# A change to a kernel

A Trainium2 kernel in Tile. Each change is traced through the code before it is run; then its result is given, and at the end why.

## The inputs

From the reference program:

~~~python
D_MODEL = 2048
BATCH = 1
SEQ = 512
DEPTH = 1
CHUNK = 64
D_MIX = D_MODEL
D_CONV = D_MIX // 2
CONV_GROUPS = 8
CONV_WIDTH = 3
D_GLA_V = D_MIX - D_CONV
GLA_HEADS = 4
GLA_DV = D_GLA_V // GLA_HEADS
GLA_DK = GLA_DV // 2
D_GLA_K = GLA_HEADS * GLA_DK
GATE_RANK = 16
GATE_NORMALIZER = 16.0
D_FF = 4 * D_MODEL
EPS = 1e-6
IN_SIZES = (D_CONV, D_CONV, D_CONV, D_GLA_K, D_GLA_K, D_GLA_V, D_GLA_V, GATE_RANK)
D_IN = sum(IN_SIZES)
kernel_name = "hymba_conv_gla_sqrelu_block"
_drawn_inputs = setup_inputs
def setup_inputs(seed: int = 0) -> dict:
    key = jax.random.key(seed)
    ks = jax.random.split(key, 14)
    f32 = jnp.float32
    nrm = lambda k, shape, s: jax.random.normal(k, shape, f32) * s
    gain = lambda k, shape: 1.0 + 0.02 * jax.random.normal(k, shape, f32)
    return {
        "x": jax.random.normal(ks[0], (BATCH, SEQ, D_MODEL), f32),
        "norm1_g": gain(ks[1], (DEPTH, D_MODEL)),
        "w_in": nrm(ks[2], (DEPTH, D_MODEL, D_IN), D_MODEL ** -0.5),
        "w_gate_up": nrm(ks[3], (DEPTH, GATE_RANK, D_GLA_K), GATE_RANK ** -0.5),
        "b_gate": nrm(ks[4], (DEPTH, D_GLA_K), 0.1),
        "conv_w": nrm(ks[5], (DEPTH, D_CONV, CONV_WIDTH), CONV_WIDTH ** -0.5),
        "conv_norm_g": gain(ks[6], (DEPTH, D_CONV)),
        "gla_norm_g": gain(ks[7], (DEPTH, GLA_DV)),
        "w_out": nrm(ks[8], (DEPTH, D_MIX, D_MODEL), D_MIX ** -0.5),
        "norm2_g": gain(ks[9], (DEPTH, D_MODEL)),
        "w_ff1": nrm(ks[10], (DEPTH, D_MODEL, D_FF), D_MODEL ** -0.5),
        "w_ff2": nrm(ks[11], (DEPTH, D_FF, D_MODEL), D_FF ** -0.5),
        "norm_f_g": gain(ks[12], (D_MODEL,)),
    }
def setup_inputs(seed=0):
    import zlib
    import numpy as np
    out = dict(_drawn_inputs(seed))
    spreads = {}
    factors = {'b_gate': 3.608,
     'conv_norm_g': 4.672,
     'gla_norm_g': 7.89,
     'norm2_g': 3.511,
     'norm_f_g': 2.913}
    for name, (base, spread) in spreads.items():
        noise = np.random.default_rng([zlib.crc32(name.encode()), seed]).standard_normal(out[name].shape)
        drawn = base * np.exp(spread * noise) if base else spread * noise
        out[name] = __import__('jax').numpy.asarray(drawn.astype(out[name].dtype))
    for name, factor in factors.items():
        out[name] = (out[name] * factor).astype(out[name].dtype)
    return out
~~~

## The kernel

This version passes the check below. Parts that the changes do not touch are left out, as marked.

~~~python
from contextlib import ExitStack, nullcontext
import concourse.bass as bass
import concourse.tile as tile
from concourse import mybir
from concourse.masks import make_identity
from concourse._compat import with_exitstack
F32 = mybir.dt.float32
F32R = mybir.dt.float32r
AF = mybir.ActivationFunctionType
ALU = mybir.AluOpType
PSUM = bass.MemoryType.PSUM
P = 128
SEQ = 512
D = 2048
NT = SEQ // P
KT = D // P
D_CONV = 1024
NG = 8
HEADS = 4
DK = 128
DV = 256
CHUNK = 64
NCHUNK = SEQ // CHUNK
RANK = 16
D_FF = 4 * D
EPS = 1e-6
UNIT = 1056
HALF = SEQ // 2
NPAIR = D_FF // (2 * P)
# ... lines 30 to 36 stand in the diff
    ctx, tc, x, x_t, w_low, w_v, w_pairs, w_feat, w_gate, conv_w, conv_g, g1, g2, gla_g, gf,
    w_out, w_out_tail, w_ff1, w_ff2, w_ff2_short, w_ff2_last, out,
):
    nc = tc.nc
    V, S, T, G = nc.vector, nc.scalar, nc.tensor, nc.gpsimd
    const = ctx.enter_context(tc.tile_pool(name="const", bufs=1))
    act = ctx.enter_context(tc.tile_pool(name="act", bufs=1))
    wp = ctx.enter_context(tc.tile_pool(name="wp", bufs=2))
    front = ctx.enter_context(ExitStack())
    ps = front.enter_context(tc.tile_pool(name="ps", bufs=1, space=PSUM))
    def bank(name, tag="mm"):
        return ps.tile([P, 512], F32, name=name, tag=tag, bufs={"mm": 4, "aux": 2, "one": 2}[tag])
# ... lines 49 to 51 left out
    def unit(src, n, name, pieces=1, before=None):
        raw = wp.tile([P, UNIT], F32, name=f"raw_{name}", tag="raw", bufs=RAWS)
        hi = wp.tile([P, UNIT], F32R, name=f"hi_{name}", tag="hi", bufs=3)
        lo = wp.tile([P, UNIT], F32R, name=f"lo_{name}", tag="lo", bufs=3)
        m = n // pieces
        for p in range(pieces):
            c = slice(p * m, (p + 1) * m)
            if before:
                before(p)
            nc.sync.dma_start(raw[:, c], src[:, c])
            last_cast[0] = S.copy(hi[:, c], raw[:, c])
            V.tensor_tensor(out=lo[:, c], in0=raw[:, c], in1=hi[:, c].bitcast(F32), op=ALU.subtract)
        return hi, lo
    def mm3(dst, l, r, start, stop):
        T.matmul(dst, l[0], r[0], start=start, stop=False)
        T.matmul(dst, l[0], r[1], start=False, stop=False)
        T.matmul(dst, l[1], r[0], start=False, stop=stop)
# ... lines 69 to 71 left out
    def parts(name, kt):
        if kt % 2 == 0 or (name, kt // 2) not in pair_tiles:
            pair_tiles[name, kt // 2] = [
                slot(f"{name}{p}_{kt // 2}", kt // 2 + 8 * n, [P, 2, SEQ]) for n, p in enumerate("hl")
            ]
        return [t[:, kt % 2, :] for t in pair_tiles[name, kt // 2]]
    def split_scaled(src, g, name, kt):
        hi, lo = parts(name, kt)
        S.activation(hi, src, AF.Copy, scale=g)
        V.scalar_tensor_tensor(out=lo, in0=src, scalar=g, in1=hi.bitcast(F32), op0=ALU.mult, op1=ALU.subtract)
        return hi, lo
    def split(src, name, kt, into=None):
        hi, lo = into or parts(name, kt)
        S.copy(hi, src)
        V.tensor_tensor(out=lo, in0=src, in1=hi.bitcast(F32), op=ALU.subtract)
        return hi, lo
    def rsqrt_of(dst, a, pool, name):
# ... lines 89 to 98 stand in the diff
        V.scalar_tensor_tensor(out=t, in0=dst, scalar=-0.5, in1=dst, op0=ALU.mult, op1=ALU.mult)
        V.tensor_tensor(out=t, in0=t, in1=a, op=ALU.mult)
        V.scalar_tensor_tensor(out=dst, in0=t, scalar=1.5, in1=dst, op0=ALU.add, op1=ALU.mult)
    def sum_parts(dst, w, hl):
        T.matmul(dst, w, hl[0], start=True, stop=False)
        T.matmul(dst, w, hl[1], start=False, stop=True)
    def mean_eps(a, ss, n):
        V.tensor_scalar(out=a, in0=ss, scalar1=1.0 / n, scalar2=EPS, op0=ALU.mult, op1=ALU.add)
# ... lines 107 to 110 left out
    S.activation(warm, warm, AF.Copy, scale=warm)
# ... lines 112 to 114 left out
    cgt = const_tile("cgt", [P, NG])
    cwt = const_tile("cwt", [P, 3 * NG])
    for t, s in ((g2t, g2), (cgt, conv_g), (cwt, conv_w)):
# ... lines 118 to 121 left out
    r1 = const_tile("r1", [P, NT])
    r1b = const_tile("r1b", [P, SEQ])
    onesg = const_tile("onesg", [P, P])
    V.memset(onesg, 1.0 / P)
    onesr = const_tile("onesr", [P, P], F32R)
    S.copy(onesr, onesg)
    later = const_tile("later", [P, P])
    V.memset(later, 1.0 / 16.0)
    G.affine_select(
        out=later, in_=later, pattern=[[-1, P]], compare_op=ALU.is_gt, fill=0.0,
        base=0, channel_multiplier=1,
    )
    V.memset(later[CHUNK:, :CHUNK], 0.0)
# ... lines 135 to 138 left out
    V.memset(block[:CHUNK, 0:1], 1.0 / 16.0)
    V.memset(block[CHUNK:, 1:2], 1.0 / 16.0)
    def feature_major(wsrc, src, name, hook=None):
        b = bank(f"fm_{name}")
        for kt in range(KT):
            if kt % 8 == 0:
                h, l = unit(wsrc[:, kt * P : (kt + 8) * P], 1024, f"{name}_{kt}")
            c = slice(kt % 8 * P, (kt % 8 + 1) * P)
            mm3(b, (h[:, c], l[:, c]), src[kt], kt == 0, kt == KT - 1)
            if hook:
                hook(kt)
        return b
    def token_major(src, wsrc, w0, nunit, ncol, ktu, name, put, hook=None, before=None, ready=(), ahead=None):
        bs = [bank(f"tm_{name}{i}") for i in range(NT)]
        last = nunit * ktu - 1
        for j in range(nunit):
            if j < len(ready):
                h, l = ready[j]
            else:
                h, l = unit(wsrc[w0 + j], ktu * ncol, f"{name}_{j}", *((2, before) if before and j == 0 else ()))
            for i in range(NT):
                t = slice(i * P, (i + 1) * P)
                for m in range(ktu):
                    kt = j * ktu + m
                    c = slice(m * ncol, (m + 1) * ncol)
                    mm3(bs[i][:, :ncol], (src[kt][0][:, t], src[kt][1][:, t]), (h[:, c], l[:, c]), kt == 0, kt == last)
            if hook:
                hook(j)
        if ahead:
            ahead()
# ... lines 169 to 180 stand in the diff
            hi = wp.tile([P, UNIT], F32R, name=f"hi_{name}", tag="hi", bufs=3)
            lo = wp.tile([P, UNIT], F32R, name=f"lo_{name}", tag="lo", bufs=3)
        else:
            hi, lo = (own.tile([P, n], F32R, name=f"{e}_{name}", tag=f"own{e}") for e in ("hi", "lo"))
        S.copy(hi[:, :n], src)
        V.tensor_tensor(out=lo[:, :n], in0=src, in1=hi[:, :n].bitcast(F32), op=ALU.subtract)
        return hi, lo
    def plus(in0, in1, n, name, into=None):
        w = into
        if w is None:
# ... lines 191 to 198 stand in the diff
                w[1] = plus(b11, b12, n, f"{name}5")
                w["early"] = f == 6
            if f == 6:
                w[3] = plus(w[1], b21, n, f"{name}6", None if w["early"] else w[1])
            if f == 4:
                w[4] = plus(w[3], b22, n, f"{name}4", w[3])
            if f == 7:
                w[7] = plus(b11, b21, n, f"{name}7")
            v = {1: b12, 3: b21, 2: b22, 5: w.get(1), 6: w.get(3), 4: w.get(4), 7: w.get(7)}[f]
            return split_w(v, n, f"{name}{f}", own)
        return parts_of
    keep = front.enter_context(ExitStack())
    kp = keep.enter_context(tc.tile_pool(name="kp", bufs=1))
    kk = kp.tile([P, NT, 512], F32, name="kk", tag="kk")
    alow = kp.tile([P, NT, RANK], F32, name="alow", tag="alow")
    ss1 = kp.tile([P, NT, 2], F32, name="ss1", tag="ss1")
    a1 = kp.tile([P, NT], F32, name="a1", tag="a1")
    r1sq = kp.tile([P, NT], F32, name="r1sq", tag="r1sq")
    def along_free(dst, col, factor, name, pool):
        b = bank(f"{name}_ps", "one")
        d = None
        for i in range(NT + 1):
            if i:
                T.matmul(b[:, (i - 1) * P : i * P], onesg, d, start=True, stop=True)
            if i < NT:
                d = pool.tile([P, P], F32, name=f"{name}_d{i}", tag="diag", bufs=1)
                V.tensor_scalar_mul(d, ident, col[:, i : i + 1])
                yield
        S.activation(dst, b, AF.Copy, scale=factor)
# ... lines 228 to 234 stand in the diff
    banks_taken = [0]
    def next_bank(name):
        tag = ("mm", "mm", "mm", "mm", "aux", "aux", "one", "one")[banks_taken[0] % 8]
        banks_taken[0] += 1
        return bank(name, tag)
    with tc.tile_pool(name="mb", bufs=1) as mb:
        sums.append(mb)
        uforms = [{} for _ in range(KT // 2)]
        xp = [None] * (KT // 2)
        def x_pair(p):
            tag = ("b4", "b4", "w")[p % 3]
            xp[p] = mb.tile([P, 2, SEQ], F32, name=f"xt_{p}", tag=tag, bufs={"b4": 4, "w": 2}[tag])
            return xp[p]
        def load_u(p):
            part = x_pair(p)
            nc.sync.dma_start(part, x_t[:, 2 * p : 2 * p + 2, :])
            for m in range(2):
                S.activation(part[:, m, :], part[:, m, :], AF.Copy, scale=g1t[:, 2 * p + m : 2 * p + m + 1])
                u.append(parts("u", 2 * p + m))
            hi, lo = pair_tiles["u", p]
            S.copy(hi, part)
            V.tensor_tensor(out=lo, in0=part, in1=hi.bitcast(F32), op=ALU.subtract)
        def load_first(kt):
            part = (xp[kt // 2] if kt % 2 else x_pair(kt // 2))[:, kt % 2, :]
            nc.sync.dma_start(part, x_t[:, kt, :])
            S.activation(part, part, AF.Copy, scale=g1t[:, kt : kt + 1])
            u.append(split(part, "u", kt))
        def u_forms(p):
            b = xp[p].rearrange("p a (b c) -> p (a b) c", b=2)
            t75, t63 = (
                mb.tile([P, 2, HALF], F32, name=f"uf{n}_{p}", tag=("q", "t", "x", "v")[p % 2 * 2 + n]) for n in range(2)
            )
            V.tensor_tensor(
                out=t75, in0=b[:, 1:2, :].to_broadcast([P, 2, HALF]), in1=b[:, 0:4:3, :], op=ALU.subtract
            )
            V.tensor_tensor(out=t63[:, 0, :], in0=b[:, 0, :], in1=t75[:, 1, :], op=ALU.subtract)
            V.tensor_tensor(out=t63[:, 1, :], in0=b[:, 2, :], in1=t63[:, 0, :], op=ALU.subtract)
            hi, lo = (mb.tile([P, 4, HALF], F32R, name=f"U{q}{p}", tag=f"U{q}{p}") for q in "hl")
            for n, t in enumerate((t75, t63)):
                S.copy(hi[:, 2 * n : 2 * n + 2, :], t)
                V.tensor_tensor(
                    out=lo[:, 2 * n : 2 * n + 2, :], in0=t, in1=hi[:, 2 * n : 2 * n + 2, :].bitcast(F32),
                    op=ALU.subtract,
# ... lines 278 to 280 left out
            h1, h2 = slice(0, HALF), slice(HALF, SEQ)
            for f, m, c in ((1, 0, h1), (2, 1, h1), (4, 1, h2)):
                uforms[p][f] = [z[:, m, c] for z in pair_tiles["u", p]]
        low = [[next_bank(f"tm_t{n}{i}") for i in range(NT)] for n in range(2)]
        for j in range(4):
# ... lines 286 to 288 left out
            for n in range(2):
                h, l = unit(w_low[4 * n + j], 1056, f"t{n}_{j}", *((4, load_first) if j == n == 0 else ()))
                for i in range(NT):
                    t = slice(i * P, (i + 1) * P)
                    for m in range(4):
                        kt = 4 * j + m
                        c = slice(m * 264, (m + 1) * 264)
                        mm3(
                            low[n][i][:, :264], (u[kt][0][:, t], u[kt][1][:, t]), (h[:, c], l[:, c]),
                            kt == 0, kt == KT - 1,
                        )
            if j:
                u_forms(2 * j - 2)
                u_forms(2 * j - 1)
# ... lines 303 to 310 stand in the diff
            for i in range(NT):
                for c in range(2):
                    xi = mb.tile([P, D // 2], F32, name=f"x_{i}{c}", tag="b4", bufs=4)
                    nc.gpsimd.dma_start(xi, x[i * P : (i + 1) * P, c * (D // 2) : (c + 1) * (D // 2)])
                    S.activation(xi, xi, AF.Square, accum_out=ss1[:, i, c : c + 1])
                    yield
            V.tensor_reduce(out=a1, in_=ss1, op=ALU.add, axis=mybir.AxisListType.X)
            mean_eps(a1, a1, D)
            rsqrt_of(r1, a1, mb, "r1")
            V.tensor_tensor(out=r1sq, in0=r1, in1=r1, op=ALU.mult)
# ... lines 321 to 327 stand in the diff
                V.tensor_tensor(out=t, in0=dst[f].rearrange("p (a b) -> p a b", a=2), in1=in1, op=kind)
                had[name] = t
            def block(f, q, in1, kind):
                t = mb.tile([P, 2, HALF], F32, name=f"c{q}_{n}", tag="b4", bufs=4)
# ... lines 332 to 340 stand in the diff
                        for i in range(2):
                            t = slice(i * P, (i + 1) * P)
                            for e, (l, r) in enumerate(((ah, hi), (ah, lo), (al, hi))):
                                T.matmul(
                                    dst[f][:, i * HALF : (i + 1) * HALF], l[:, t], r[:, c],
                                    start=grp == k == i == e == 0, stop=grp == 1 and k == 3 and e == 2,
                                    skip_group_check=True,
                                )
                    next(steps1, None)
                    if grp == 0:
                        continue
                    if f == 1:
                        had["q"] = mb.tile([P, 2, HALF], F32, name=f"q_{n}", tag="q")
                        S.copy(had["q"], dst[f].rearrange("p (a b) -> p a b", a=2))
                    if f == 6:
                        value(f, "t", had["q"], ALU.subtract)
                    if f == 5:
                        value(f, "x", had["t"], ALU.add)
                    if f == 3:
                        block(f, 0, had["x"], ALU.add)
                    if f == 7:
                        value(f, "v", had["t"], ALU.add)
                        block(f, 2, had["x"], ALU.add)
                    if f == 2:
                        block(f, 1, had["q"], ALU.add)
                    if f == 4:
                        block(f, 3, had["v"], ALU.subtract)
        for n in range(2):
            project_v(n)
        for _ in steps1:
            pass
        def feature_pair(g, name):
            forms = block_forms(w_pairs, 4 * g, 1024, name)
            def product(f, dst, start):
                hi, lo = forms(f)
                for p in range(KT // 2):
                    c = slice(p * P, (p + 1) * P)
                    sh, sl = uforms[p][f]
                    for m, (l, r) in enumerate(((hi, sh), (hi, sl), (lo, sh))):
                        T.matmul(
                            dst[:, :HALF], l[:, c], r, start=start and p == m == 0,
                            stop=p == KT // 2 - 1 and m == 2, skip_group_check=True,
                        )
            def half(tag):
                return mb.tile([P, HALF], F32, name=f"{tag}_{name}", tag=tag)
            ba, bc, bd, bb, be = (next_bank(f"{k}_{name}") for k in "acdbe")
            y = mb.tile([P, 2, SEQ], F32, name=f"y_{name}", tag="b4", bufs=4)
            product(1, ba, True)
            q1 = half("q")
            S.copy(q1, ba[:, :HALF])
            product(5, bc, True)
            q5 = half("x")
            S.copy(q5, bc[:, :HALF])
            product(7, bd, True)
            product(3, bc, False)
            product(6, bb, True)
            u_ = half("t")
            V.tensor_tensor(out=u_, in0=bb[:, :HALF], in1=q1, op=ALU.subtract)
            v_ = half("v")
            V.tensor_tensor(out=v_, in0=bd[:, :HALF], in1=u_, op=ALU.add)
            V.tensor_tensor(out=y[:, 0, :HALF], in0=bc[:, :HALF], in1=u_, op=ALU.add)
            V.tensor_tensor(out=y[:, 0, HALF:], in0=q5, in1=v_, op=ALU.add)
            product(2, ba, False)
            product(4, be, True)
# ... lines 405 to 431 stand in the diff
            b = bank("altr", "aux")
            for i in range(NT):
                T.transpose(b[:96, i * P : (i + 1) * P], al3[:, i, :].bitcast(F32), ident)
            S.copy(alt, b[:96, :])
        mag = wide("mag", "og0")
        ls = wide("ls", "og1")
        def gate_in(i):
            b = bank(f"lg_{i}", "aux")
            T.matmul(b, alt[:, i * P : (i + 1) * P], g3, start=True, stop=True)
            S.activation(mag[:, i, :], b, AF.Abs)
            V.tensor_scalar_min(ls[:, i, :], b, 0.0)
        def gate_log():
            S.activation(mag, mag, AF.Exp, scale=-1.0)
            S.activation(mag, mag, AF.Ln, bias=1.0)
            V.tensor_tensor(out=ls, in0=ls, in1=mag, op=ALU.subtract)
        def gate_decay(i):
            hl = [mix.tile([P, 512], F32R, name=f"ls{p}_{i}", tag=f"{'hc'[i % 2]}{p}") for p in "hl"]
            split(ls[:, i, :], None, None, hl)
            b = bank(f"rc_{i}", "aux")
            sum_parts(b, laterr, hl)
            t = mix.tile([P, 512], F32, name=f"ge_{i}", tag="ha")
            S.activation(t, b, AF.Exp)
            for dst, c in ((kd[1], slice(CHUNK, P)), (kk, slice(0, CHUNK))):
                V.scalar_tensor_tensor(
                    out=dst[c, i, :], in0=kk[c, i, :], scalar=r1sq[c, i : i + 1], in1=t[c],
                    op0=ALU.mult, op1=ALU.mult,
                )
            G.memset(kk[CHUNK:, i, :], 0.0)
            for h in range(HEADS):
                o = h * NCHUNK + 2 * i
                T.matmul(
                    dec_ps[:, o : o + 2], ls[:, i, h * DK : (h + 1) * DK], block,
                    start=True, stop=True, skip_group_check=True,
                )
            if i == NT - 1:
                S.activation(dec, dec_ps[:, : HEADS * NCHUNK], AF.Exp)
        vq = {}
        def load_head(h):
            vv = mix.tile([P, NT, DV], F32, name=f"vv_{h}", tag="vv", bufs=3)
            nc.gpsimd.dma_start(vv, v_keep[h])
            qt = mix.tile([P, SEQ], F32, name=f"q_{h}", tag="q", bufs=3)
            nc.gpsimd.dma_start(qt, q_keep[h // 2][:, h % 2, :])
            vq[h] = vv, qt
        og = []
        def gate_setup():
            V.tensor_tensor(out=r1sb, in0=r1b, in1=r1b, op=ALU.mult)
            V.memset(graw, 0.0)
            for p in (0, 32, 64):
                nc.gpsimd.dma_start(graw[p : p + RANK + 1, :], w_gate)
            load_head(0)
            load_head(1)
            G.memset(kd[1][:CHUNK], 0.0)
            for i in range(NT):
# ... lines 485 to 488 left out
            for p in (0, 32):
                S.copy(al3[:, :, p : p + RANK], alow)
            V.tensor_tensor(
                out=al3[:, :, 64 : 64 + RANK], in0=alow, in1=al3[:, :, 0:RANK].bitcast(F32), op=ALU.subtract
            )
        def gates():
            yield from (None,) * 10
            gate_setup()
            yield from (None,) * 6
            gate_alt()
            yield from along_free(eab, a1, float(P) * EPS, "eab", mix)
            V.tensor_copy(g3, graw)
            V.tensor_tensor(out=g3[32:64], in0=graw[32:64], in1=g3[32:64].bitcast(F32), op=ALU.subtract)
            yield from (None,) * 3
            for i in range(NT):
                gate_in(i)
                yield
            gate_log()
            yield from (None,) * 20
            for i in range(NT):
                gate_decay(i)
                yield from (None,) * 4
            og.extend(wide(f"og_{n}", f"og{n}") for n in range(2))
# ... lines 512 to 522 stand in the diff
                T.matmul(
                    kv[:, :DV], kd[c % 2][:, i, h * DK : (h + 1) * DK], vv[:, i, :],
                    start=True, stop=True,
                )
                st = mix.tile([P, DV], F32, name=f"st_{c}{h}", tag="st", bufs=4)
                if c == 0:
# ... lines 529 to 545 stand in the diff
            V.tensor_tensor(out=sq[0], in0=sq[0], in1=sq[1], op=ALU.add)
            hl = [mix.tile([P, SEQ], F32R, name=f"os{p}_{h}", tag=f"h{p}") for p in "hl"]
            split(sq[0], None, None, hl)
            yield from (None,) * 8
            m = bank(f"om_{h}", "one")
            sum_parts(m, onesr, hl)
            a = mix.tile([P, SEQ], F32, name=f"oa_{h}", tag="ha")
            V.scalar_tensor_tensor(out=a, in0=m, scalar=0.5 / DK, in1=eab, op0=ALU.mult, op1=ALU.add)
            rs = mix.tile([P, SEQ], F32, name=f"ors_{h}", tag="hs1")
            rsqrt_of(rs, a, mix, f"o{h}")
            for d in range(2):
                k = 2 * h + d
                g = og[k // 4][:, k % 4, :]
                t = mix.tile([P, SEQ], F32, name=f"oy_{k}", tag="hs0")
                V.scalar_tensor_tensor(
                    out=t, in0=o[d], scalar=glag[:, d : d + 1], in1=rs, op0=ALU.mult, op1=ALU.mult
                )
# ... lines 563 to 582 stand in the diff
            for k in (1, 2):
# ... lines 584 to 608 stand in the diff
            if kt < 8:
                yt[kt] = split(og[kt // 4][:, kt % 4, :], "y", kt)
            elif kt < 15:
# ... lines 612 to 636 stand in the diff
    a_parts = {q: [tc.dram_tile([4, P, 4, HALF], F32R, name=f"a_{e}{q}") for e in "hl"] for q in range(0, 8, 2)}
    a_last = tc.dram_tile([2, P, 4, HALF], F32, name="a_last")
    c_keep = [[tc.dram_tile([P, 2, HALF], F32, name=f"c_keep{n}{q}") for q in range(4)] for n in range(4)]
    sums.append(ctx.enter_context(tc.tile_pool(name="wt", bufs=1, reuse_waits="tile")))
    hf = ctx.enter_context(tc.tile_pool(name="hf", bufs=1))
    late = ExitStack()
    res = late.enter_context(tc.tile_pool(name="res", bufs=1))
    chunks = [slice(0, 512), slice(512, 1024), slice(1024, 1536), slice(1536, 1792), slice(1792, 2048)]
    xs = [
        [None] * NT for _ in chunks
    ]
    def load_xs(n):
        for i in range(NT):
# ... lines 650 to 659 left out
    ss2 = const_tile("ss2", [P, NT, 5])
    r2 = const_tile("r2", [P, NT])
    wide_forms = {}
    hforms = [{} for _ in range(KT // 2)]
    PLACES = {7: 0, 5: 1, 3: 2, 1: 3, 6: 5, 2: 6, 4: 7}
    h_tiles, summed = {}, set()
    def h_load(p, pool):
        h = h_tiles[p] = pool.tile([P, 8, HALF], F32, name=f"h_{p}", tag="h", bufs=2)
        for e, k0 in ((0, 3), (1, 6)):
            kt = 2 * p + e
            n, k = divmod(kt, 4) if kt < 12 else divmod(kt - 6, 2)
            b = bank(f"htr_{kt}", "aux")
            for i in range(NT):
# ... lines 673 to 688 left out
        V.tensor_tensor(out=h[:, 5, :], in0=h[:, 3, :], in1=h[:, 1, :], op=ALU.subtract)
        V.tensor_tensor(out=h[:, 2, :], in0=h[:, 6, :], in1=h[:, 5, :], op=ALU.subtract)
# ... lines 691 to 698 left out
                        hf.tile([P, 4, HALF], F32R, name=f"S{q}{f}", tag=f"h{2 * n + m}") for m, q in enumerate("hl")
# ... lines 700 to 718 left out
    with tc.tile_pool(name="n2", bufs=1) as n2:
        ready = {}
        def first_weights():
            forms = block_forms(w_ff1, 0, 1024, "f1_0")
# ... lines 723 to 725 left out
        def out_chunk(n, wsrc, w0, nunit, ncol, ktu, hook, ready=(), ahead=None):
            def put(i, b):
                xc = xs[n][i][:, :ncol]
                last_added[0] = V.tensor_tensor(out=xc, in0=b[:, :ncol], in1=xc, op=ALU.add)
                sq = bank(f"sq2_{n}{i}", "one")
# ... lines 731 to 735 left out
        def steps_of(n, at):
            def hook(j):
                if j == 1 and n:
                    with tc.issue_after(last_cast[0].ins):
                        for i in range(NT):
                            xc = xs[n - 1][i][:, : chunks[n - 1].stop - chunks[n - 1].start]
                            S.activation(xc, xc, AF.Copy, scale=r1[:, i : i + 1])
                for what, p in at.get(j, ()):
                    what(p, n2)
# ... lines 745 to 757 left out
        def multiply(f, dst, start, pairs=range(8)):
# ... lines 759 to 776 left out
        V.tensor_reduce(out=a2, in_=ss2, op=ALU.add, axis=mybir.AxisListType.X)
# ... lines 778 to 780 left out
        V.tensor_tensor(out=r2, in0=r2, in1=a2, op=ALU.mult)
        V.tensor_tensor(out=r2, in0=r2, in1=r2, op=ALU.mult)
# ... lines 783 to 785 left out
    stage = ctx.enter_context(tc.tile_pool(name="stage", bufs=1, reuse_waits="tile"))
# ... lines 787 to 789 left out
    def in_slot(slot, name, dt=F32R):
        return slot[0].tile([P, 4, HALF], dt, name=name, tag=slot[1])
    aforms = {}
    raw_forms = {}
    def form_load(blk, grp, k):
# ... lines 795 to 802 left out
        raw = stage.tile([P, 4, HALF], F32, name=name, tag="st", bufs=4)
        nc.gpsimd.dma_start(raw[:, :m, :], a_keep[2 * blk + grp][PLACE[f]][:, :m, :])
        raw_forms[blk, grp, k] = raw
    def form_split(blk, grp, k):
        f = ORDERS[grp][k]
        raw = raw_forms[blk, grp, k]
# ... lines 809 to 816 left out
        V.tensor_tensor(out=lo[:, :m, :], in0=raw[:, :m, :], in1=hi[:, :m, :].bitcast(F32), op=ALU.subtract)
# ... lines 818 to 832 left out
        for p, _, what, g, k in sorted(todo, key=lambda t: t[:2]):
# ... lines 834 to 837 left out
    with tc.tile_pool(name="f1", bufs=1, reuse_waits="tile") as f1:
        for g in range(NPAIR):
# ... lines 840 to 842 left out
            forms = block_forms(w_ff1, 4 * g, 1024, f"f1_{g}") if g else ready["forms"]
# ... lines 844 to 869 left out
            v_ = half("v")
# ... lines 871 to 893 left out
            hi = stage.tile([P, 4, HALF], F32R, name=f"yh_{g}", tag="st", bufs=4)
# ... lines 895 to 900 left out
    with tc.tile_pool(name="ff", bufs=1, reuse_waits="tile") as ff:
# ... lines 902 to 946 left out
        for blk in range(4):
            for n in range(4):
                dst = {f: fbank(f"f2_{blk}{n}{f}") for f in ORDERS[1]}
                had = {}
                for grp in range(2):
                    m = 2 if (blk, grp) == (3, 1) else 4
                    src, i0 = (
# ... lines 954 to 956 left out
                    forms = block_forms(src, i0, m * HALF, f"f2_{blk}{n}{grp}")
# ... lines 958 to 969 left out
        slots = first + second[:7]
# ... lines 971 to 980 left out
        def last_weights(n):
            for j in range(2):
                raw = wp.tile([P, UNIT], F32, name=f"raw_e{n}{j}", tag="raw", bufs=RAWS)
# ... lines 984 to 988 left out
        order = (0, 2, 1, 3)
        last_weights(order[0])
        a = []
        for g in range(2):
            raw = stage.tile([P, 4, HALF], F32, name=f"st_e{g}", tag="st", bufs=4)
            nc.sync.dma_start(raw, a_last[g])
            hl = pair_split(raw, f"e{g}")
# ... lines 996 to 999 left out
        gft = [stage.tile([P, 4, HALF], F32, name=f"gft{c}", tag="st", bufs=4) for c in range(2)]
# ... lines 1001 to 1007 left out
        for i in range(NT):
            t = slice(i * P, (i + 1) * P)
            ti = slice(i % 2 * P, (i % 2 + 1) * P)
            x3 = [flat(x3t[i], n) for n in range(4)]
            for n in order:
# ... lines 1013 to 1016 left out
                V.scalar_tensor_tensor(
                    out=x3[n], in0=b, scalar=r2[:, i : i + 1], in1=x3[n], op0=ALU.mult, op1=ALU.add
                )
                sq = ff.tile([P, 2, HALF], F32, name=f"sq3_{n}{i}", tag="c", bufs=4)
                S.activation(sq.rearrange("p a b -> p (a b)"), x3[n], AF.Square, accum_out=ss3[:, i, n : n + 1])
                if n < 3:
                    V.tensor_tensor(out=x3[n], in0=x3[n], in1=flat(gft, n), op=ALU.mult)
            a3 = ff.tile([P, 1], F32, name=f"a3_{i}", tag="a3", bufs=2)
            r3 = ff.tile([P, 1], F32, name=f"r3_{i}", tag="r3", bufs=2)
            V.tensor_reduce(out=a3, in_=ss3[:, i, :], op=ALU.add, axis=mybir.AxisListType.X)
            mean_eps(a3, a3, D)
            rsqrt_of(r3, a3, ff, f"f{i}")
            cs = [slice(n * 512, (n + 1) * 512) for n in range(4)]
# ... lines 1030 to 1032 left out
            V.scalar_tensor_tensor(
                out=x3[3], in0=x3[3], scalar=r3, in1=flat(gft, 3), op0=ALU.mult, op1=ALU.mult
            )
            for n in (2, 0, 3, 1):
                nc.sync.dma_start(out[t, cs[n]], x3[n])
def laid_out(inputs):
    import numpy as np
    get = lambda n: np.ascontiguousarray(inputs[n])
    def units(w, ktu, ncol):
        k, n = w.shape
        w = w.reshape(k // (P * ktu), ktu, P, n // ncol, ncol).transpose(3, 0, 2, 1, 4)
        return np.ascontiguousarray(w).reshape(-1, P, ktu * ncol)
# ... lines 1045 to 1053 stand in the diff
        w = w.reshape(m, 2, P, 2, 4, HALF).transpose(4, 1, 3, 2, 0, 5).reshape(4, 4, P, m * HALF)
        return w[:, [1, 0, 2, 3]]
    f2 = np.stack([quarters(ff2[1024 * q : 1024 * (q + 1)], 4) for q in range(7)])
    f2_full = np.concatenate([f2[:6].reshape(3, 2, 4, 4, P, 1024).transpose(0, 2, 1, 3, 4, 5).reshape(-1, P, 1024),
                              f2[6].reshape(-1, P, 1024)])
    def feature_pairs(w):
        n = w.shape[1] // (2 * P)
        w = w.reshape(8, 2, P, n, 2, P).transpose(3, 1, 4, 2, 0, 5).reshape(n, 4, P, 8 * P)
        return np.ascontiguousarray(w[:, [1, 0, 2, 3]]).reshape(4 * n, P, 8 * P)
    wv = w[:, V0:O0].reshape(2, 4, 2, P, 2, 2, HALF).transpose(4, 0, 2, 5, 3, 1, 6).reshape(4, 4, P, 4 * HALF)
    return {
        "x": get("x")[0],
# ... lines 1066 to 1072 stand in the diff
        "conv_g": get("conv_norm_g")[0].reshape(NG, P).T,
        "g1": get("norm1_g")[0].reshape(KT, P).T,
        "g2": get("norm2_g")[0].reshape(KT, P).T,
        "gla_g": get("gla_norm_g")[0].reshape(2, P).T,
        "gf": get("norm_f_g")[None],
        "w_out": units(wo[:, :1536], 2, 512),
        "w_out_tail": units(wo[:, 1536:], 4, HALF),
        "w_ff1": feature_pairs(get("w_ff1")[0]),
# ... lines 1081 to 1084 left out
def build(nc, shapes):
    args = [nc.dram_tensor(f"in_{n}", s, F32, kind="ExternalInput").ap() for n, s in shapes.items()]
    args.append(nc.dram_tensor("out_0", (SEQ, D), F32, kind="ExternalOutput").ap())
    with tile.TileContext(nc) as tc:
        hymba_kernel(tc, *args)
def kernel(**inputs):
    import numpy as np
    import concourse.bacc as bacc
    from concourse.bass_utils import run_bass_kernel_spmd
    arrays = {n: np.ascontiguousarray(a) for n, a in laid_out(inputs).items()}
# ... lines 1095 to 1098 left out
~~~

## The check

Each version is built for the chip and then run in the instruction-level simulator with its race detector on. The run must end, and the outputs must be finite and agree with the reference within bounds. A version can fail by a data race, a semaphore race, a deadlock, NaN or inf, wrong values, a read of memory that it has not written, or a refusal by the build. The simulator fills memory that was never written with NaN and refuses most reads of bytes that still belong to an earlier tile. Tile gives a tile its slot at its first write; tiles of one tag take their slots in the order in which the code first writes them, while other ready work may be reordered; a deadlock over slots is found when the kernel is built.

## Change 1, to the kernel above

~~~diff
--- before.py
+++ after.py
@@ -30,7 +30,7 @@
 FORMS = (1, 5, 7, 3, 6, 2, 4)
 RAWS = 4
 ORDERS = ((1, 3, 2, 5, 7, 6, 4), (1, 6, 5, 3, 7, 2, 4))
-NCB = 6
+NPRE = 2
 Q0, K0, V0, O0, A0 = 3072, 3584, 4096, 5120, 6144
 @with_exitstack
 def hymba_kernel(
@@ -89,10 +89,9 @@
         t = pool.tile(list(a.shape), F32, name=f"t_{name}", tag=f"rs_t{a.shape[1]}", bufs=1)
         if a.shape[1] == SEQ:
             S.activation(dst, a, AF.Abs_reciprocal_sqrt)
-            for _ in range(2):
-                S.activation(t, dst, AF.Square)
-                V.scalar_tensor_tensor(out=t, in0=t, scalar=0.5, in1=a, op0=ALU.mult, op1=ALU.mult)
-                V.scalar_tensor_tensor(out=dst, in0=t, scalar=1.5, in1=dst, op0=ALU.subtract, op1=ALU.mult)
+            S.activation(t, dst, AF.Square)
+            V.scalar_tensor_tensor(out=t, in0=t, scalar=-0.5, in1=a, op0=ALU.mult, op1=ALU.mult)
+            V.scalar_tensor_tensor(out=dst, in0=t, scalar=1.5, in1=dst, op0=ALU.add, op1=ALU.mult)
             return
         S.activation(dst, a, AF.Sqrt)
         V.reciprocal(dst, dst)
@@ -169,12 +168,12 @@
         for i in range(NT):
             put(i, bs[i])
     sums = []
-    def load_quarters(src, i0, n, name):
-        raws = []
-        for q in range(4):
+    def load_quarters(src, i0, n, name, order=(0, 1, 2, 3)):
+        raws = [None] * 4
+        for q in order:
             raw = wp.tile([P, UNIT], F32, name=f"raw_{name}{q}", tag="raw", bufs=RAWS)
             nc.sync.dma_start(raw[:, :n], src[i0 + q])
-            raws.append(raw[:, :n])
+            raws[q] = raw[:, :n]
         return raws
     def split_w(src, n, name, own=None):
         if own is None:
@@ -191,8 +190,8 @@
             w = sums[-1].tile([P, 1024], F32, name=f"w_{name}", tag="w", bufs=2)[:, :n]
         V.tensor_tensor(out=w, in0=in0, in1=in1, op=ALU.add)
         return w
-    def block_forms(src, i0, n, name):
-        b12, b11, b21, b22 = load_quarters(src, i0, n, name)
+    def block_forms(src, i0, n, name, order=(0, 1, 2, 3)):
+        b12, b11, b21, b22 = load_quarters(src, i0, n, name, order)
         w = {}
         def parts_of(f, own=None):
             if f in (5, 6) and 1 not in w:
@@ -228,7 +227,8 @@
     v_keep = [tc.dram_tile([P, NT, DV], F32, name=f"v_keep{h}") for h in range(HEADS)]
     og_keep = [tc.dram_tile([P, 2, SEQ], F32, name=f"og_keep{h}") for h in range(HEADS)]
     q_keep = [tc.dram_tile([P, 2, SEQ], F32, name=f"q_keep{h}") for h in range(HEADS // 2)]
-    cb_keep = [tc.dram_tile([P, 2, SEQ], F32, name=f"cb_keep{h}") for h in range(NCB // 2)]
+    cb_keep = [tc.dram_tile([P, 2, SEQ], F32, name=f"cb_keep{h}") for h in range(NG // 2)]
+    ch_keep = [[tc.dram_tile([P, 2, SEQ], F32, name=f"{n}_keep{h}") for h in range(NPRE // 2)] for n in ("cc", "ch")]
     u = []
     w_ready = []
     yt = [None] * KT
@@ -303,8 +303,7 @@
         for i in range(NT):
             S.copy(alow[:, i, :], low[0][i][:, :RANK])
             V.tensor_copy(kk[:, i, 0:248], low[0][i][:, RANK:264])
-        for i in range(NT):
-            S.copy(kk[:, i, 248:512], low[1][i][:, :264])
+        later_copies = [lambda i=i: S.copy(kk[:, i, 248:512], low[1][i][:, :264]) for i in range(NT)]
         u_forms(6)
         u_forms(7)
         def norm1():
@@ -321,7 +320,7 @@
             yield from along_free(r1b, r1, float(P), "r1b", mb)
         steps1 = norm1()
         def project_v(n):
-            dst = {f: next_bank(f"v_{n}{f}") for f in ORDERS[1]}
+            dst = {}
             had = {}
             def value(f, name, in1, kind):
                 t = mb.tile([P, 2, HALF], F32, name=f"{name}_{n}", tag=name)
@@ -332,9 +331,13 @@
                 V.tensor_tensor(out=t, in0=dst[f].rearrange("p (a b) -> p a b", a=2), in1=in1, op=kind)
                 nc.gpsimd.dma_start(v_keep[2 * n + q % 2][:, q // 2 * 2 : q // 2 * 2 + 2, :], t)
             for grp in range(2):
-                forms = block_forms(w_v, 4 * (2 * n + grp), 1024, f"v{n}{grp}")
+                forms = block_forms(w_v, 4 * (2 * n + grp), 1024, f"v{n}{grp}", (0, 2, 3, 1) if grp == 0 else (0, 1, 2, 3))
                 for f in ORDERS[grp]:
                     hi, lo = forms(f)
+                    if f not in dst:
+                        while len(dst) > 1 and later_copies:
+                            later_copies.pop(0)()
+                        dst[f] = next_bank(f"v_{n}{f}")
                     for k in range(4):
                         c = slice(k * HALF, (k + 1) * HALF)
                         ah, al = uforms[4 * grp + k][f]
@@ -405,27 +408,36 @@
             S.copy(y[:, 1, :HALF], ba[:, :HALF])
             V.tensor_tensor(out=y[:, 1, HALF:], in0=be[:, :HALF], in1=v_, op=ALU.subtract)
             return y
-        for g in range(HEADS):
-            y = feature_pair(g, f"og{g}")
+        def times_r1(y):
             V.tensor_tensor(
                 out=y, in0=y, in1=r1b.rearrange("p (a b) -> p a b", a=1).to_broadcast([P, 2, SEQ]), op=ALU.mult
             )
+        for g in range(HEADS):
+            y = feature_pair(g, f"og{g}")
+            times_r1(y)
             S.activation(y, y, AF.Silu)
             nc.gpsimd.dma_start(og_keep[g], y)
-        for g in range(2):
-            nc.gpsimd.dma_start(q_keep[g], feature_pair(HEADS + g, f"q{g}"))
-        for g in range(NCB // 2):
-            nc.gpsimd.dma_start(cb_keep[g], feature_pair(HEADS + 2 + g, f"cb{g}"))
+        g0 = HEADS
+        for n in range(2):
+            for g in range(NPRE // 2):
+                y = feature_pair(g0, f"c{'ch'[n]}{g}")
+                times_r1(y)
+                nc.gpsimd.dma_start(ch_keep[n][g], y)
+                g0 += 1
+        for keep_to in (*q_keep, *cb_keep):
+            nc.gpsimd.dma_start(keep_to, feature_pair(g0, f"p{g0}"))
+            g0 += 1
     with tc.tile_pool(name="mix", bufs=1, reuse_waits="tile") as mix:
         def wide(name, tag, bufs=1):
             return mix.tile([P, NT, 512], F32, name=name, tag=tag, bufs=bufs)
         r1sb = mix.tile([P, SEQ], F32, name="r1sb", tag="r1sb")
         eab = mix.tile([P, SEQ], F32, name="eab", tag="eab")
-        graw = mix.tile([96, 512], F32, name="graw", tag="cv")
-        g3 = mix.tile([96, 512], F32R, name="g3", tag="ca")
+        temps = mix.tile([P, NT, 512], F32R, name="temps", tag="yr", bufs=2)
+        graw = mix.tile([96, 512], F32, name="graw", tag="ha")
+        g3 = temps[:96, 1, :]
         kd = [kk, wide("kk_odd", "kk2")]
         al3 = mix.tile([P, NT, 96], F32R, name="al3", tag="al3")
-        alt = mix.tile([96, SEQ], F32R, name="alt", tag="up")
+        alt = temps[:96, 2, :]
         dec_ps = bank("dec", "one")
         dec = mix.tile([P, HEADS * NCHUNK], F32, name="dec_s", tag="dec_s")
         def gate_alt():
@@ -512,11 +524,18 @@
             for h in range(HEADS):
                 nc.gpsimd.dma_start(og[h // 2][:, h % 2 * 2 : h % 2 * 2 + 2, :], og_keep[h])
         def gla(h):
-            state = [None]
+            states = []
             o = [bank(f"o_{h}{d}", "aux") for d in range(2)]
             if h + 2 < HEADS:
                 load_head(h + 2)
             vv, qt = vq[h]
+            def outputs(c):
+                t = slice(c * CHUNK, (c + 1) * CHUNK)
+                for d in range(2):
+                    T.matmul(
+                        o[d][:, t], states[c][:, d * P : (d + 1) * P], qt[:, t], start=True, stop=True,
+                        skip_group_check=True,
+                    )
             for c in range(NCHUNK):
                 i = c // 2
                 kv = bank(f"kv_{c}{h}", "one")
@@ -529,17 +548,14 @@
                     V.tensor_copy(st, kv[:, :DV])
                 else:
                     V.scalar_tensor_tensor(
-                        out=st, in0=state[0], scalar=dec[:, h * NCHUNK + c : h * NCHUNK + c + 1],
+                        out=st, in0=states[-1], scalar=dec[:, h * NCHUNK + c : h * NCHUNK + c + 1],
                         in1=kv[:, :DV], op0=ALU.mult, op1=ALU.add,
                     )
-                state[0] = st
+                states.append(st)
+                if c:
+                    outputs(c - 1)
                 yield from (None,) * 4
-                t = slice(c * CHUNK, (c + 1) * CHUNK)
-                for d in range(2):
-                    T.matmul(
-                        o[d][:, t], st[:, d * P : (d + 1) * P], qt[:, t], start=True, stop=True,
-                        skip_group_check=True,
-                    )
+            outputs(NCHUNK - 1)
             sq = [mix.tile([P, SEQ], F32, name=f"osq_{h}{d}", tag=f"hs{d}") for d in range(2)]
             for d in range(2):
                 S.activation(sq[d], o[d], AF.Square)
@@ -563,20 +579,33 @@
                 V.tensor_tensor(out=g, in0=t, in1=g, op=ALU.mult)
             yield
         yraw = []
-        def conv(j, hook, hook_last):
+        def conv(j, hook, hook_last, before_last):
             if j % 4 == 0:
                 yraw.append(wide(f"y_{j}", "yr", bufs=2))
-            if j < NCB:
+            def tiles():
                 cb = mix.tile([P, SEQ], F32, name=f"cb_{j}", tag="cb", bufs=2)
                 nc.gpsimd.dma_start(cb, cb_keep[j // 2][:, j % 2, :])
-            n = 2 * j + max(0, j - NCB)
-            b = feature_major(w_feat[n], u, f"cc{j}", hook)
-            cc = mix.tile([P, SEQ], F32, name=f"cc_{j}", tag="cc")
-            V.tensor_tensor(out=cc, in0=b, in1=r1sb, op=ALU.mult)
-            b = feature_major(w_feat[n + 1], u, f"ch{j}", hook)
-            up = mix.tile([P, SEQ + 2], F32, name=f"up_{j}", tag="up")
-            V.memset(up[:, 0:2], 0.0)
+                return cb, mix.tile([P, SEQ], F32, name=f"cc_{j}", tag="hs0" if j < NPRE else "cc")
+            def up_tile():
+                up = mix.tile([P, SEQ + 2], F32, name=f"up_{j}", tag="up")
+                V.memset(up[:, 0:2], 0.0)
+                return up
+            if j < NPRE:
+                (cb, cc), up = tiles(), up_tile()
+                nc.gpsimd.dma_start(cc, ch_keep[0][j // 2][:, j % 2, :])
+                nc.gpsimd.dma_start(up[:, 2:], ch_keep[1][j // 2][:, j % 2, :])
+                yield from (None,) * (8 if j else 20)
+                b = up[:, 2:]
+            else:
+                n = 2 * (j - NPRE)
+                b = feature_major(w_feat[n], u, f"cc{j}", hook)
+                cb, cc = tiles()
+                V.tensor_tensor(out=cc, in0=b, in1=r1sb, op=ALU.mult)
+                before_last()
+                b = feature_major(w_feat[n + 1], u, f"ch{j}", hook_last)
+                up = up_tile()
             V.tensor_tensor(out=up[:, 2:], in0=b, in1=cc, op=ALU.mult)
+            yield
             cv = mix.tile([P, SEQ], F32, name=f"cv_{j}", tag="cv")
             w = lambda k: cwt[:, 3 * j + k : 3 * j + k + 1]
             S.activation(cv, up[:, 0:SEQ], AF.Copy, scale=w(0))
@@ -584,25 +613,25 @@
                 V.scalar_tensor_tensor(
                     out=cv, in0=up[:, k : k + SEQ], scalar=w(k), in1=cv, op0=ALU.mult, op1=ALU.add
                 )
-            if j >= NCB:
-                cb = feature_major(w_feat[n + 2], u, f"cb{j}", hook_last)
+                yield
             V.tensor_tensor(out=cv, in0=cb, in1=cv, op=ALU.mult)
-            sq = mix.tile([P, SEQ], F32, name=f"csq_{j}", tag="cc")
+            sq = mix.tile([P, SEQ], F32, name=f"csq_{j}", tag="hs1" if j < NPRE else "cc")
             S.activation(sq, cv, AF.Square)
             hl = [mix.tile([P, SEQ], F32R, name=f"cs{p}_{j}", tag=f"c{p}") for p in "hl"]
+            yield
             split(sq, None, None, hl)
-            def norm():
-                m = bank(f"cm_{j}", "one")
-                sum_parts(m, onesr, hl)
-                a = mix.tile([P, SEQ], F32, name=f"ca_{j}", tag="ca")
-                V.tensor_tensor(out=a, in0=m, in1=eab, op=ALU.add)
-                rs = mix.tile([P, SEQ], F32, name=f"crs_{j}", tag="up")
-                rsqrt_of(rs, a, mix, f"c{j}")
-                V.scalar_tensor_tensor(
-                    out=yraw[j // 4][:, j % 4, :], in0=cv, scalar=cgt[:, j : j + 1], in1=rs,
-                    op0=ALU.mult, op1=ALU.mult,
-                )
-            return norm
+            yield from (None,) * 8
+            m = bank(f"cm_{j}", "one")
+            sum_parts(m, onesr, hl)
+            a = mix.tile([P, SEQ], F32, name=f"ca_{j}", tag="ca")
+            V.tensor_tensor(out=a, in0=m, in1=eab, op=ALU.add)
+            rs = mix.tile([P, SEQ], F32, name=f"crs_{j}", tag="up")
+            rsqrt_of(rs, a, mix, f"c{j}")
+            V.scalar_tensor_tensor(
+                out=yraw[j // 4][:, j % 4, :], in0=cv, scalar=cgt[:, j : j + 1], in1=rs,
+                op0=ALU.mult, op1=ALU.mult,
+            )
+            yield
         def y_conv(j):
             yt[8 + j] = split(yraw[j // 4][:, j % 4, :], "y", 8 + j)
         def y_last(kt):
@@ -612,25 +641,38 @@
                 y_conv(kt - 8)
             if kt in (5, 9):
                 w_ready.append(unit(w_out[len(w_ready)], 1024, f"ready{kt}"))
+        def in_turn(*gens):
+            for g in gens:
+                yield from g
         def all_steps():
-            yield from gates()
+            ahead = in_turn(*(conv(j, None, None, None) for j in range(NPRE)))
+            for _ in gates():
+                next(ahead, None)
+                yield
+            yield from ahead
             for h in range(HEADS):
                 yield from gla(h)
                 yield from (None,) * 6
         steps = all_steps()
-        norm = None
-        for j in range(NG):
-            calls = [0]
-            def hook(kt):
-                if calls[0] == 18 and norm:
-                    norm()
-                calls[0] += 1
+        rest = [iter(())]
+        calls = [0]
+        def hook(kt):
+            calls[0] += 1
+            next(steps, None)
+            if calls[0] % 2:
                 next(steps, None)
-            norm = conv(j, hook, y_last if j == NG - 1 else hook)
-            if j == NG - 2:
-                for _ in steps:
+            next(rest[0], None)
+        def flush():
+            for g in (steps, rest[0]):
+                for _ in g:
                     pass
-        norm()
+        for j in range(NPRE, NG):
+            last = j == NG - 1
+            g = conv(j, hook, y_last if last else hook, flush if last else lambda: None)
+            next(g)
+            rest[0] = g
+        for _ in rest[0]:
+            pass
         y_conv(NG - 1)
     keep.close()
     a_keep = [tc.dram_tile([7, P, 4, HALF], F32, name=f"a_keep{q}") for q in range(8)]
@@ -1045,9 +1087,10 @@
     w = get("w_in")[0]
     t0 = np.concatenate([w[:, A0:], w[:, K0:V0]], axis=1)
     feat = []
-    for j in range(NG):
-        for base in (D_CONV, 2 * D_CONV) + (0,) * (j >= NCB):
+    for j in range(NPRE, NG):
+        for base in (D_CONV, 2 * D_CONV):
             feat.append(w[:, base + j * P : base + (j + 1) * P])
+    pairs = [w[:, O0:A0], *(w[:, c : c + NPRE * P] for c in (D_CONV, 2 * D_CONV)), w[:, Q0:K0], w[:, : NG * P]]
     wo = np.concatenate([get("w_out")[0][1024:], get("w_out")[0][:1024]])
     ff2 = get("w_ff2")[0]
     def quarters(w, m):
@@ -1066,7 +1109,7 @@
         "x_t": get("x")[0].T.reshape(KT, P, SEQ).transpose(1, 0, 2),
         "w_low": units(t0, 4, 264),
         "w_v": np.ascontiguousarray(wv[:, [1, 0, 2, 3]]).reshape(-1, P, 4 * HALF),
-        "w_pairs": feature_pairs(np.concatenate([w[:, O0:A0], w[:, Q0:K0], w[:, : NCB * P]], axis=1)),
+        "w_pairs": feature_pairs(np.concatenate(pairs, axis=1)),
         "w_feat": units(np.concatenate(feat, axis=1), 16, 128),
         "w_gate": np.concatenate([get("w_gate_up")[0], get("b_gate")], axis=0),
         "conv_w": get("conv_w")[0].reshape(NG, P, 3).transpose(1, 0, 2).reshape(P, 3 * NG),
~~~

### Trace

1. The diff, in order.
   - `NCB` goes and `NPRE = 2` comes in.
   - `rsqrt_of` does one refinement on [P, 512] tiles, with signs changed.
   - `load_quarters` and `block_forms` take an `order` (tag `raw`, 4 slots).
   - DRAM: `cb_keep` has 4 tiles, and `ch_keep` is 2 lists of 1.
   - `kk` copies from `low[1]` move into `project_v`, which takes its banks lazily.
   - `times_r1` is added, and the order of the feature pairs changes.
   - `g3` and `alt` become slices of `temps` (tag `yr`, 2 slots); `graw` moves to tag `ha`.
   - `gla` issues each chunk's output one chunk later.
   - `conv` becomes a generator. Convs 0 and 1 run inside `all_steps`, the others partly in `rest[0]`. Tags include `up`, `cv`, `cb`, `cc`, `ca`, `ch`, `cl`, `hs0`, `hs1`.
   - Host: `feat` and `pairs` are rebuilt.

2. `rsqrt_of`: t = dst², then −0.5·t·a, then (t + 1.5)·dst. This is the Newton step with correct sign. One step squares the relative error of the starting value. The Trainium skill gives no error figure for `Abs_reciprocal_sqrt`, so only the algebra closes here.

3. `order=(0, 2, 3, 1)`: `raws[q] = raw[:, :n]` keeps the names, so b12, b11, b21, b22 are bound correctly. `ORDERS[0]` begins 1, 3, 2, which read b12, b21, b22; form 5 needs b11, loaded last. Four raws fill four slots, and all their readers precede the next block in the code. Closed.

4. Lazy banks: `low` took eight banks: mm×4, aux×2, one×2. Group 0 takes f=1, 3, 2, 5 in mm, 7 and 6 in aux, 4 in one. At f=2, `len(dst)` is 2, so all four `later_copies` are emitted. The first aux bank comes at f=7, after them. The mm banks from `low[0]` are read by the `alow` and `kk` copies already emitted. `r1b_ps` is first written at call 10 of `steps1` and read at call 13, while `v_04` holds the other `one` slot. `v_11` comes after 14 calls. Closed.

5. Pairs: O gives 4, cc 1, ch 1, Q 2, cb 4, twelve in all. `g0` runs 4 (cc), 5 (ch), 6–7 (q), 8–11 (cb), matching `pairs`. `w_feat` has two columns blocks for each j ≥ 2, and `n = 2 * (j - NPRE)` matches. For j < 2, cc·r1 times ch·r1 equals the old cc·r1²·ch. `steps1` has been drained before, so `r1b` exists. Values close.

6. `temps`, `y_0`, `y_4` share two `yr` slots. `temps` is last read in `gate_in`, and `y_4` is written much later. `graw` (tag `ha`) is read for `g3` before `ge_0` takes the tag. `conv(0)` appends `yraw[0]` at the first step, before conv 2 uses it. Closed.

7. `gla`: `outputs(c - 1)` reads `states[c - 1]`. At most two or so of the four `st` slots are needed, and the last output is issued after the loop. Closed.

8. Do convs 0, 1 and 2 overlap on single-slot tags? First, the trips of `ahead`, numbered by `next`:
   - conv 0: 1–20 are the waits; 21 writes the product in `up_0`; 22 and 23 do `cv_0`; 24 reads `cb_0`; 25 splits; 25–32 are waits; 33 is the norm.
   - conv 1: 34 writes `up_1` and begins 8 waits (34–41); 42 product; 43 and 44 `cv_1`; 45 multiply and square; 46 split; 46–53 waits; 54 norm.

   The norm at 54 writes `crs_1` with `tag="up"` and reads `in0=cv`, that is `cv_1`, with `in1=rs`.

9. Does `gates()` last that long? It yields 10 + 6 + 4 (`along_free`) + 3 + 4 + 20 + 16 = 63 times, each with one `next(ahead, None)`. So step number and `ahead` number agree through 54, and draining by `yield from ahead` never hastens conv 1.

10. How many steps has the foreground made when conv 2 writes `up_2`? `hook` makes one step, and another when `calls[0] % 2`. `feature_major` calls it 16 times: 24 steps. After the cc product 24 steps are done, and `cb_2` is taken; `cb_0` was read at step 24, so two `cb` slots suffice. `before_last` is empty for j = 2. After the ch product, 48 steps are done. Then `up = up_tile()` memsets `up_2`.

    At 48, conv 1 is in its waits: `up_1` has had all its readers (42–44), so `up_2` may take the slot. `crs_1` comes later, at 54. The first-write order of tag `up` is therefore `up_1`, `up_2`, `crs_1`. The pool has `bufs=1` and no `bufs` is given for `up` or `cv`.

11. What releases `up_2`? Its last readers are conv 2's `S.activation(cv, up[:, 0:SEQ], ...)` and the two `scalar_tensor_tensor` taps, all writing `cv_2`. These are emitted through `next(rest[0], None)` during conv 3's first `feature_major`. At kt = 0, `calls[0]` is 33, odd, so steps 49 and 50 run and then `rest[0]` writes `cv_2` for the first time. That is before step 54. Tag `cv` order: `cv_1`, `cv_2`, in one slot.

12. Can reordering of ready work free this?
    - `cv_2`'s first write needs `cv_1` released, thus conv 1's last `scalar_tensor_tensor` in its norm.
    - That instruction needs `crs_1`, whose slot needs `up_2` released.
    - `up_2` is released only after the taps that write `cv_2`.

    Each waits on the next, and no member is ready. Moving `crs_1` ahead of `up_2` would break the order in which the code first writes the tag. The cycle is in slots, so engine timing does not matter, and `reuse_waits="tile"` adds no second slot.

13. Does any flush rescue it? `flush` is called only for the last j, after conv 2's taps are already in the code order. No.

14. Other overlap: `gate_decay(1)` at step 52 writes tags `ch` and `cl`, whose holders `cs_1` are read by `sum_parts` at step 54. `cm_1` needs only a `one` bank, and `dec_ps` holds one of two, so that wait resolves alone. For j = 3 the foreground would take `up_3` after 96 steps, when convs 1 and 2 are complete. The fault is between conv 1 and conv 2.

15. Weighing: layout, values and banks close, and the reduced Newton count is a minor open risk. The slot cycle `cv_1` → `crs_1` → `up_2` → `cv_2` follows from the counts 48, 50 and 54 and holds on every schedule that keeps first-write order. A slot deadlock found at the build is the forecast, before any value is computed.

Verdict before the run: it deadlocks (chance of passing: 12 in 100).

### Result

The version deadlocked.

~~~text
DeadlockException: Deadlock detected!
Tile og_1_4845 (needed by I-4848, InstDMACopy from kernel.py::525) is waiting for a slot of tag 'og1' of pool 'mix' (bufs=1); all of that tag's slots are held by ls_4464.
Tile vv_3_5082 (needed by I-5083, InstDMACopy from kernel.py::483) is waiting for a slot of tag 'vv' of pool 'mix' (bufs=3); all of that tag's slots are held by vv_0_4506, vv_1_4510, vv_2_4852.
Tile q_3_5084 (needed by I-5085, InstDMACopy from kernel.py::485) is waiting for a slot of tag 'q' of pool 'mix' (bufs=3); all of that tag's slots are held by q_0_4508, q_1_4512, q_2_4854.
Tile yh_4_5872 (needed by I-5874, InstTensorCopy from kernel.py::85) is waiting for a slot of tag 's4' of pool 'act' (bufs=1); all of that tag's slots are held by uh_4_427.
Tile cb_4_5132 (needed by I-5133, InstDMACopy from kernel.py::587) is waiting for a slot of tag 'cb' of pool 'mix' (bufs=2); all of that tag's slots are held by cb_2_4594, cb_3_4899.
Tile cv_2_4736 (needed by I-4737, InstActivation from kernel.py::611) is waiting for a slot of tag 'cv' of pool 'mix' (bufs=1); all of that tag's slots are held by cv_1_4687.
Tile crs_1_4775 (needed by I-4777, InstActivation from kernel.py::91) is waiting for a slot of tag 'up' of pool 'mix' (bufs=1); all of that tag's slots are held by up_2_4723.
Tile fm_cc5_5241 (needed by I-5248, InstMatmult from kernel.py::66) is waiting for a slot of tag 'mm' of pool 'ps' (bufs=4); all of that tag's slots are held by fm_cc3_4726, fm_cc4_5009, fm_ch3_4903, fm_ch4_5136.
Tile hi_ch5_8_5414 (needed by I-5417, InstTensorCopy from kernel.py::62) is waiting for a slot of tag 'hi' of pool 'wp' (bufs=3); all of that tag's slots are held by hi_cc5_0_5243, hi_cc5_8_5301, hi_ch5_0_5366.
Tile raw_ch6_8_5641 (needed by I-5644, InstDMACopy from kernel.py::61) is waiting for a slot of tag 'raw' of pool 'wp' (bufs=4); all of that tag's slots are held by raw_cc6_0_5470, raw_cc6_8_5528, raw_ch5_8_5413, raw_ch6_0_5593.
[cut]
~~~

## Trying a fix

Steps 8 to 12 found it. The message's `cv_2_4736` waits for `cv_1_4687`, and `crs_1_4775` for `up_2_4723`: the step-12 cycle. Norm 1 at 54 must precede `up_2` at 48. Shortening conv 0's new 20 waits keeps every tag; the printed list is cut.

~~~diff
--- before.py
+++ after.py
@@ -595,5 +595,5 @@
                 nc.gpsimd.dma_start(cc, ch_keep[0][j // 2][:, j % 2, :])
                 nc.gpsimd.dma_start(up[:, 2:], ch_keep[1][j // 2][:, j % 2, :])
-                yield from (None,) * (8 if j else 20)
+                yield from (None,) * (8 if j else 12)
                 b = up[:, 2:]
             else:
~~~

Norm 0 moves from 33 to 25, after `eab` is written at 21; norm 1 moves from 54 to 46, before `up_2` at 48 and `cv_2` at 50. The `up` order becomes `up_1`, `crs_1`, `up_2`. Tags `ch` and `cl` are also free before `gate_decay(1)` at 52. Remaining risks are `ls` of `gate_decay(3)` waiting on `cs_2` until norm 2, which should resolve, and the accuracy of one Newton step. Passing looks likely. Chance of passing: 82 in 100.

The patched version passed the check.

The run confirms that with conv 0's waits at 12 the build ends and the outputs agree; the patched version was not run on a chip. The patch cures the fault by putting norm 1 before `up_2`, at the price of eight advances of conv 0's wait. Eight fewer for conv 1 would by the count also put norm 1 at 46; no run tried that.

## Why change 1 failed

A later instance must not take the last slot of a tag while an earlier instance still needs another tile of that tag and, until it has used that tile, holds something that the later one needs in order to release the slot. This follows from Tile's first-write order. Before the change, each conv's taps followed the previous conv's norm, called at `calls[0] == 18`, so no `up` or `cv` tile of the next conv came before it.

On a chip. The build stops while the instructions are being ordered, so no program exists and nothing reaches a chip.

The trace in hindsight. The forecast was right, and steps 8 to 12 decided it: the message prints the two waits that step 12 derived. Step 2 left the accuracy of the single refinement open, and the failed build computed no value that could settle it. The patched version keeps that refinement and passed, so its values are within the bounds. It also keeps the reordered loads, lazily taken banks, `temps` slices and delayed `outputs` that steps 3 to 7 closed. Step 12 relied on `bufs=1` as the default for `cv` and `up`, which the message prints.

To carry over. When a change splits a stage into generators advanced from a foreground loop that runs the same stage, count the advances at each first write of the tags that its instances share. Check that no later instance takes the last slot of a tag before an earlier instance has taken its last tile of that tag, if the later one can release the slot only after the earlier one frees another slot that it holds until it has used that last tile.
